# A change to a kernel

A Trainium2 kernel in raw Bass. Each change is traced through the code before it is run; then its result is given, and at the end why.

## The inputs

From the reference program:

~~~python
D_MODEL = 1024
BATCH = 1
SEQ = 512
DEPTH = 2
MLA_HEADS = 8
QK_NOPE_DIM = 64
QK_ROPE_DIM = 32
V_HEAD_DIM = 64
Q_LORA_RANK = 384
KV_LORA_RANK = 256
ROPE_THETA = 10000.0
Q_BLOCK = 128
MLA_WIDTH = MLA_HEADS * V_HEAD_DIM
POOL_WINDOWS = (2, 4, 8, 16)
POOL_GROUP_DIM = 64
POOL_WIDTH = len(POOL_WINDOWS) * POOL_GROUP_DIM
SG_HEADS = 4
SG_HEAD_DIM = 64
SG_WIDTH = SG_HEADS * SG_HEAD_DIM
SG_CHUNK = 128
D_MIX = MLA_WIDTH + POOL_WIDTH + SG_WIDTH
IN_COLS = Q_LORA_RANK + KV_LORA_RANK + QK_ROPE_DIM + POOL_WIDTH + 2 * SG_WIDTH
D_FF = -(-(8 * D_MODEL) // (3 * 256)) * 256
EPS = 1e-6
GRID_W = 64
CTX_LEN = 256
N_EVEN = (DEPTH + 1) // 2
N_ODD = DEPTH // 2
H_A = 4
DK_A = 128
DV_A = 128
H_B = 4
DK_B = 64
DV_B = 128
CONV_W = 3
CHUNK = 32
MIX_W = H_A * DV_A + H_B * DV_B
N_HEADS_C = 8
N_KV_C = 2
GROUP_C = N_HEADS_C // N_KV_C
HEAD_DIM = 128
AXIS_DIM = HEAD_DIM // 2
D_QKV_C = (N_HEADS_C + 2 * N_KV_C) * HEAD_DIM
D_FF_2 = ((8 * D_MODEL // 3 + 255) // 256) * 256
def setup_inputs(seed=0):
    out = dict(first_inputs(seed))
    for name, value in second_inputs(seed + 1).items():
        if name != "x":
            out[name + "_2"] = value
    return out
def setup_inputs(seed=0):
    import zlib
    import numpy as np
    out = dict(_drawn_inputs(seed))
    spreads = {}
    factors = {'q_norm': 8.0,
     'kv_norm': 6.834,
     'norm_g_2': 2.742,
     'hgrn_lb_2': 4.798,
     'ab_out_g_2': 8.0,
     'attn_qk_g_2': 8.0}
    for name, (base, spread) in spreads.items():
        noise = np.random.default_rng([zlib.crc32(name.encode()), seed]).standard_normal(out[name].shape)
        drawn = base * np.exp(spread * noise) if base else spread * noise
        out[name] = __import__('jax').numpy.asarray(drawn.astype(out[name].dtype))
    for name, factor in factors.items():
        out[name] = (out[name] * factor).astype(out[name].dtype)
    return out
~~~

## The kernel

This version passes the check below. Parts that the changes do not touch are left out, as marked.

~~~python
from contextlib import ExitStack, contextmanager
import numpy as np
import concourse.bass as bass
from concourse import mybir
F32 = mybir.dt.float32
F32R = mybir.dt.float32r
I32 = mybir.dt.int32
ALU = mybir.AluOpType
ACT = mybir.ActivationFunctionType
AX = mybir.AxisListType
P = 128
PICKED = 12
SIDE = 16
SHIFT = 0
T = 512
TC = 256
D = 1024
KD = D // P
DEPTH = 2
EPS = 1e-6
QL, KVL, ROPE, POOLW, SGW = 384, 256, 32, 256, 256
NH, NOPE, VD = 8, 64, 64
# ... lines 23 to 26 left out
FT = F // P
# ... lines 28 to 37 left out
    def did(self, engine, *names):
        self.n[engine] = self.n.get(engine, 0) + 1
        self.also(engine, *names)
        return 1
# ... lines 42 to 45 left out
    def at(self, engine, name, i=None):
        marks, bodies = self.known
        if not marks:
            return 1
        n, loop = marks[engine, name]
        if loop is None:
            return n
        body, times = bodies[engine, loop]
        return n + (times - 1 if i is None else i) * body
# ... lines 55 to 69 left out
    def turns(self, engine, handle, name, times, done=0):
# ... lines 71 to 78 left out
def tables():
    cols = {}
# ... lines 81 to 98 left out
    row, column = (t // 64).astype(np.float32), (t % 64).astype(np.float32)
# ... lines 100 to 112 left out
    same = s // CHUNK == q // CHUNK
# ... lines 114 to 117 left out
    place = np.zeros((P, 8, P))
# ... lines 119 to 128 left out
    at, parts = {}, []
    for name, a in cols.items():
        a = np.ascontiguousarray(a, np.float32)
        at[name] = (sum(x.shape[1] for x in parts), a.shape[1])
        parts.append(a)
    return np.concatenate(parts, axis=1), at
def build(nc, a, out, scratch, known):
    tally = Tally(known)
    did, at, now = tally.did, tally.at, tally.now
    ctx = ExitStack()
    with ctx:
        lowest = (nc.sbuf_base + 63) // 64 * 64
        top = nc.sbuf_base + nc.sbuf_bytes_remaining
        def size(shape):
            return 4 * int(np.prod(shape[1:]))
        def place(name, shape, dtype, offset):
            assert offset + size(shape) <= top, (name, offset, top)
            return nc.alloc_sbuf_tensor_at(name, list(shape), dtype, offset=offset)
        cursor = [lowest]
        def keep(name, shape, dtype=F32):
            t = place(name, shape, dtype, cursor[0])
            cursor[0] += (size(shape) + 31) // 32 * 32
            return t
        def lay(start, *wanted):
            made = []
            for name, shape, dtype in wanted:
                made.append(place(name, shape, dtype, start))
                start += (size(shape) + 63) // 64 * 64
            return (*made, start)
# ... lines 158 to 161 left out
        ncol, eps = keep("ncol", [P, 40]), keep("eps", [P, 1])
        WH1 = keep("WH1", [P, SLOT + SIDE], F32R)
        g_mix, g_ffn, g_final, rope_cols = keep("g_mix", [P, DEPTH, KD]), keep("g_ffn", [P, DEPTH, KD]), keep("g_final", [P, KD]), keep("rope_cols", [P, 4])
        WL0 = keep("WL0", [P, SLOT + SIDE], F32R)
        g_q, g_kv, g_pool = keep("g_q", [P, DEPTH, QL // P]), keep("g_kv", [P, DEPTH, KVL // P]), keep("g_pool", [P, DEPTH, 2])
        conv, g_ab = keep("conv", [P, 3, 4]), keep("g_ab", [P, KD])
        WL1 = keep("WL1", [P, SLOT + SIDE], F32R)
        cvec, squared_x, lbs, lbn = keep("cvec", [P, KD, 2]), keep("squared_x", [P, 2, 4]), keep("lbs", [P, 2, HA]), keep("lbn", [P, 2, HA])
        dec = keep("dec", [P, 2, 4])
        WH, WL = (WH0, WH1), (WL0, WL1)
        sq = keep("sq", [P, 2, T])
# ... lines 173 to 185 stand in the diff
        pool_edge, bsel, b_s, w_n, e = lay(arena, ("pool_edge", [P, 34], F32), ("bsel", [33, P], F32), ("b_s", [33, 2, P], F32), ("w_n", [P, 2, P], F32))
        assert e <= arena + size([P, 2, T])
# ... lines 188 to 194 left out
        vtok, _ = lay(end, ("vtok", [P, 4, NH * VD], F32))
        pm, pt0, send = lay(vend, ("pm", [P, 4, T], F32), ("pt0", [P, 4, T], F32))
        pt1, _ = lay(latents, ("pt1", [P, 4, T], F32))
        pt2, _ = lay(latents + size([P, 3, T]) * 2, ("pt2", [P, 4, T], F32))
        pt = (pt0, pt1, pt2)
        prow, vstage = lay(vend, ("prow", [P, 2, T + 2 * PAD], F32))
        pw, pd, vr, _ = lay(vstage, ("pw", [P, 2, T + 2 * PAD], F32), ("pd", [P, 2, T], F32), ("vr", [P, 16], F32))
        vsq, _ = lay(vstage, ("vsq", [P, 4 * SGW], F32))
        qT, kend = lay(send, ("qT", [P, NH, T], F32))
        kT, end1 = lay(kend, ("kT", [P, NH, T], F32))
        posi, posf, posn, _ = lay(send, ("posi", [P, T], I32), ("posf", [P, T], F32), ("posn", [P, T], F32))
        smx, _ = lay(end1, ("smx", [P, 4, 4], F32))
        FH, FL, silu, _ = lay(stage, ("FH", [P, QUARTERS[0], T], F32R), ("FL", [P, QUARTERS[0], T], F32R), ("silu", [P, 2, T], F32))
        w_s, w_sT, w_p, sgrow, _ = lay(stage + 76 * 1024, ("w_s", [P, 4, P], F32), ("w_sT", [P, 4, P], F32),
                                       ("w_p", [P, 2, P], F32), ("sgrow", [P, SGW], F32))
# ... lines 210 to 214 left out
        place_r, _ = lay(lasting2 - size([P, P]) - size([P, 8, P]), ("place_r", [P, 8, P], F32R))
        silu1, _ = lay(arena, ("silu1", [P, 2, T], F32))
        FH1, FL1, ctxend = lay(lasting2, ("FH1", [P, QUARTERS[0], T], F32R), ("FL1", [P, QUARTERS[0], T], F32R))
        cH, cL, ctxT1, _ = lay(lasting2, ("cH", [P, KD, TC], F32R), ("cL", [P, KD, TC], F32R), ("ctxT1", [P, KD, TC], F32))
        ctxin2, _ = lay(lasting2, ("ctxin2", [P, 2, D], F32))
        ctxin, _ = lay(stage + 76 * 1024, ("ctxin", [P, 2, D], F32))
# ... lines 221 to 305 left out
        gained, _ = lay(ctxend + 24 * 1024, ("gained", [P, 4, T], F32))
        ctxT, _ = lay(PT_.part, ("ctxT", [P, KD, TC], F32))
        ra_wk, rb_em, _ = lay(arena, ("ra_wk", [P, T], F32), ("rb_em", [P, T], F32))
# ... lines 309 to 319 left out
        j_y, j_tail = lay(j_end, ("j_y", [P, KD, T], F32))
        j_qH, _ = lay(j_end, ("j_qH", [P, NH, T], F32R))
        j_kH, c_kH, _ = lay(j_tail, ("j_kH", [P, 2, T], F32R), ("c_kH", [P, 2, TC], F32R))
        c_kL, _ = lay(arena, ("c_kL", [P, 2, TC], F32R))
        j_kL, _ = lay(lasting, ("j_kL", [P, 2, T], F32R))
        j_qL, _ = lay(lasting + size([P, 2, T]) + size([P, 4, 2 * P]), ("j_qL", [P, NH, T], F32R))
        five_rows = {"t": lay(PT_.five_at, ("t_five", [P, 5, T], F32))[0],
                     "m": lay(j_tail + size([P, 2, T]) + size([P, 2, TC]), ("m_five", [P, 5, T], F32))[0]}
        in_parts = lambda g: (j_qH[:, g, :], j_qL[:, g, :]) if g < NH else (j_kH[:, g - NH, :], j_kL[:, g - NH, :])
        PM = Pass("m", T, lasting + SHIFT)
        xin, _ = lay(latents, ("xin", [P, 4, D], F32))
        xtok, _ = lay(lasting + 28 * 1024 + SHIFT, ("xtok", [P, 4, D], F32))
        gdiag, _ = lay(arena, ("gdiag", [P, KD, P], F32))
        G = [ctx.enter_context(nc.psum_tensor(f"G{i}", [P, 512], F32)) for i in range(4)]
        pairs = [ctx.enter_context(nc.psum_tensor(name, [P, 1024], F32)) for name in ("SS", "MM")]
        S, M = ([pair[:, 512 * i:512 * i + 512] for i in range(2)] for pair in pairs)
        JOINT = [pair[:, T - TC:T + T] for pair in pairs]
# ... lines 337 to 342 stand in the diff
            return G[(i + 2) % 3]
        VALUES = (G[0], G[1], G[3], G[3])
        HALF_SLOTS = (rstd[:, 0:TC], sq[:, 0, 0:TC], sq[:, 0, TC:T], sq[:, 1, 0:TC], sq[:, 1, TC:T], rstd[:, TC:T], sq[:, 0, 0:TC], sq[:, 0, TC:T])
# ... lines 346 to 348 left out
        pe_done, act_done, dve_done = sem("pe_done"), sem("act_done"), sem("dve_done")
# ... lines 350 to 376 left out
        for name, n, cols in names:
# ... lines 378 to 395 left out
        for name, places in (("b0", (some, most, most, range(4))), ("t", (range(8),) * 3)):
# ... lines 397 to 399 left out
            flush[name, len(places) - 1] = (len(half_of) // 2 - 2, 2 if name == "b0" else 4)
# ... lines 401 to 406 left out
            return WH[c % 2][:, SIDE:SIDE + SLOT] if c in beside else WH[c % 2][:, 0:SLOT]
        def low(c):
# ... lines 409 to 415 stand in the diff
        block = ctx.enter_context(nc.Block())
        passes = {"c": (0, 0, 1), "t": (1, 0, 0), "k": (2, 1, 1), "m": (3, 1, 0)}
        def shift(p, part):
            _, l, v = passes[p]
            return lambda k: mod[:, l, part * KD + k, v:v + 1]
        UNITS = 4 * HA
        def unit(u):
            h, d, p = u // 4, u // 2 % 2, u % 2
            half = 1 - p if d else p
            return h, d, p, half, slice(half * TC, half * TC + TC)
        HEADS = (NH, NH + 1, *range(NH))
# ... lines 427 to 429 left out
        def _(sp):
# ... lines 431 to 480 left out
            def column(dst, src, loaded=consts_loaded):
                sp.dma_start(dst, src, allow_slow_non_contiguous=True).then_inc(loaded, 16)
            def small_operands_0():
                for l in range(DEPTH):
                    column(g_pool[:, l, :], a["pool_scale"][l].rearrange("(k p) -> p k", p=P), pooling_loaded)
                for l in range(DEPTH):
                    column(g_ffn[:, l, :], a["ffn_norm"][l].rearrange("(k p) -> p k", p=P))
                column(g_final[:, :], a["final_norm"].rearrange("(k p) -> p k", p=P))
                for v, name in enumerate(("c_2", "c_ctx_2")):
                    src = a[name][0] if name == "c_2" else a[name]
                    column(cvec[:, :, v:v + 1].rearrange("p k o -> p (k o)"), src.rearrange("(k p) -> p k", p=P))
# ... lines 492 to 499 stand in the diff
            def small_operands_2():
# ... lines 501 to 508 stand in the diff
                    column(conv[:, r, :], a["ab_conv_2"][0, r].rearrange("(k p) -> p k", p=P))
                column(g_ab[:, :], a["ab_out_g_2"][0].rearrange("(k p) -> p k", p=P))
                column(g_qk[:, :], a["attn_qk_g_2"][0].rearrange("r p -> p r"))
                column(gate_b[:, :], a["ab_gate_b_2"][0].rearrange("g h -> (g h)").rearrange("(p o) -> p o", o=1))
# ... lines 513 to 581 left out
        def _(pool):
            c0, n = a["at"]["ident"]
            pool.dma_start(ident[:, :], a["tables"][:, c0:c0 + n]).then_inc(early_loaded, 16)
            nc.gpsimd.memset(ones[:, :], 1.0).then_inc(pool_done, 1)
            nc.gpsimd.memset(eps[:, :], EPS).then_inc(pool_done, 1)
            def sides(l):
# ... lines 588 to 605 left out
                pool.dma_start(sgrow[:, :], a["sg_norm"][l:l + 1, :].broadcast_to([P, SGW])).then_inc(sides_loaded, 16)
# ... lines 607 to 615 left out
            pool.dma_start(posi[:, :], a["positions"][0:1, :].broadcast_to([P, T])).then_inc(turns_loaded, 16)
# ... lines 617 to 624 left out
            pool.wait_ge(pe_done, at("pe", "b1.att.scores"))
            pool.dma_start(ctxin[:, :, :], a["ctx_2"][0].rearrange("(t p) d -> p t d", p=P)).then_inc(ctx_loaded, 16)
            pool.wait_ge(pe_done, at("pe", f"b1.pv{NH // 2 - 1}"))
# ... lines 628 to 634 left out
            pool.wait_ge(pe_done, at("pe", "b1.dn.last"))
# ... lines 636 to 657 left out
        def _(act):
            def here():
                return now("act")
# ... lines 661 to 671 left out
            def square(n, k, src, fresh):
# ... lines 673 to 677 left out
                nc.scalar.activation(sq[:, k % 2, 0:src.shape[-1]], src, ACT.Square).then_inc(act_done, did("act", f"{n}.sq{k}"))
            stats_before = [None]
            def root(n, count, width, bank=M[0]):
                if n == "m.n1":
                    act.wait_ge(pe_done, at("pe", f"{n}.sq{KD - 1}"))
                    nc.scalar.activation(rstd[0:1, :], M[0][0:1, :], ACT.Copy).then_inc(act_done, did("act", f"{n}.row"))
# ... lines 684 to 691 stand in the diff
                nc.scalar.activation(ncol[:, 12:16], squared_x[:, int(n == "m"), :], ACT.Sqrt, bias=eps[:, 0:1], scale=1.0 / D)\
                    .then_inc(act_done, did("act", f"{n}.n2.root"))
                root_before[0] = f"{n}.n2.bc"
            root_before = [None]
            def added_square(n, k, src, fresh):
                fresh(k)
                if k == 0:
                    if stats_before[0]:
                        act.wait_ge(pe_done, at("pe", stats_before[0]))
                    dst = RUNNING[n][:, :] if n in RUNNING else rstd[:, 0:src.shape[-1]]
# ... lines 702 to 711 left out
            def rounded(n, K, H, free, cols=T, shift=None, k0=0, temp=ht, late=None, late_at=None, then=None):
                for k in range(k0, K):
# ... lines 714 to 718 left out
                    if shift:
                        nc.scalar.activation(H[:, k, 0:cols], scaled_rows(n, temp, k, cols), ACT.Identity, bias=shift(k)).then_inc(act_done, did("act", f"{n}.H{k}"))
# ... lines 721 to 746 left out
            def first_mixing(l):
# ... lines 748 to 798 left out
                nc.scalar.activation(vr[:, :], vr[:, :], ACT.Sqrt).then_inc(act_done, did("act", f"{n}.vr"))
# ... lines 800 to 813 left out
                for h in range(NH):
# ... lines 815 to 819 left out
                    nc.scalar.activation(kT[0:NOPE, h, :], G[(h // 2 + 3) % 4][r:r + 64, :], ACT.Copy, scale=MLA_SCALE).then_inc(act_done, did("act", f"{n}.kn{h}"))
# ... lines 821 to 1149 left out
            def latent_recurrence():
# ... lines 1151 to 1190 left out
                for u in range(UNITS + 2):
# ... lines 1192 to 1202 left out
                    if u == HA + 1:
                        act.wait_ge(dve_done, at("dve", "t.h.sums"))
                        nc.scalar.activation(ncol[:, 0:16], ncol[:, 0:16], ACT.Sqrt, bias=eps[:, 0:1], scale=1.0 / P)\
                            .then_inc(act_done, did("act", "t.h.root"))
# ... lines 1207 to 1222 left out
            def head_square(k):
# ... lines 1224 to 1226 left out
                nc.scalar.activation(rstd[:, :], PT_.qa[:, k, :], ACT.Square).then_inc(act_done, did("act", f"t.hs{k}"))
# ... lines 1228 to 1236 left out
            def row_root(h):
                act.wait_ge(act_done, here())
                nc.scalar.activation(ncol[:, 20:24], ncol[:, 16:20], ACT.Sqrt, bias=eps[:, 0:1], scale=1.0 / P).then_inc(act_done, did("act", f"t.hr{h}"))
# ... lines 1240 to 1251 left out
            def ended_square(k):
                if k == 0:
                    act.wait_ge(pe_done, at("pe", stats_before[0]))
                if k >= 6:
                    act.wait_ge(dve_done, at("dve", f"c.y2.ad{k - 5}"))
                act.wait_ge(dve_done, at("dve", f"c.down3.{k}"))
                nc.scalar.activation(HALF_SLOTS[k], PC.y2[:, k, :], ACT.Square).then_inc(act_done, did("act", f"c.y2.sq{k}"))
# ... lines 1259 to 1293 left out
            def projected(n, y, N, K, after=()):
                c = first[f"{n}.o"]
                for k in range(K):
                    act.wait_ge(pe_done, at("pe", f"{n}.o{k}"))
                    nc.scalar.activation(y[:, k, :], out_bank(n, k)[:, 0:N], ACT.Copy).then_inc(act_done, did("act", f"{n}.y{k}"))
                    if n != "c":
                        added_square(f"{n}.y1", k, y[:, k, :], lambda k: act.wait_ge(act_done, at("act", f"{n}.y{k}")))
                        if k == 0:
                            act.wait_ge(dve_done, at("dve", f"{n}.cols"))
                        if k >= 3:
                            act.wait_ge(dve_done, at("dve", f"{n}.y1.cad{k - 2}"))
                        nc.scalar.activation(five_rows[n][:, k % 2, :] if k else S[0][:, :], y[:, k, :], ACT.Square, scale=mcols[:, passes[n][0], 1, k:k + 1])\
                            .then_inc(act_done, did("act", f"{n}.y1.c{k}"))
# ... lines 1307 to 1311 left out
            def ended(n, y, N, which):
                if which == 1:
                    stats(f"{n}.y1", KD, None, None, N, k0=KD)
                else:
                    stats(f"{n}.y2", KD, lambda k: y[:, k, :], lambda k: act.wait_ge(dve_done, at("dve", f"{n}.down3.{k}")), N, k0=6)
# ... lines 1317 to 1320 left out
            def second_half(ps, x, between=iter(())):
# ... lines 1322 to 1324 left out
                feed_forward(n, ps.silu, N, between, (f"{n}.y2", lambda n, k: (ps.y2[:, k, :], lambda k: act.wait_ge(dve_done, at("dve", f"{n}.down3.{k}")))))
# ... lines 1326 to 1343 left out
            turned = lambda g: j_qc[:, g, :] if g < NH else j_kl[:, g - NH, :]
            def head(j):
# ... lines 1346 to 1349 left out
                nc.scalar.activation(turned(g), G[j % 4][:, :], ACT.Copy).then_inc(act_done, did("act", f"m.h{g}"))
            def head_squares(i, b):
                g = HEADS[2 * i + b]
                if i:
                    act.wait_ge(pe_done, at("pe", f"m.p{i - 1}.sum"))
# ... lines 1355 to 1357 left out
                nc.scalar.activation(sq[:, b, :], turned(g), ACT.Square).then_inc(act_done, did("act", f"m.nh{g}"))
            def head_high(g):
                act.wait_ge(dve_done, at("dve", f"m.rot{g}"))
                nc.scalar.activation(in_parts(g)[0], turned(g), ACT.Copy).then_inc(act_done, did("act", f"m.gH{g}"))
            for g in range(2):
                act.wait_ge(dve_done, at("dve", f"k.kn{g}"))
                nc.scalar.activation(c_kH[:, g, :], kc[:, g, :], ACT.Copy).then_inc(act_done, did("act", f"m.cH{g}"))
# ... lines 1365 to 1371 stand in the diff
                    head_squares(i, b)
                if i >= 2:
# ... lines 1374 to 1384 stand in the diff
                head_high(HEADS[NH - 4 + b])
            for k in range(4):
# ... lines 1387 to 1389 left out
            stats_before[0] = f"m.p{NH // 2}.sum"
# ... lines 1391 to 1411 left out
        def _(dve):
            V = nc.vector
            def here():
                return now("dve")
            def mean(n, cols=T):
                added_sums(n, cols)
                roots(n, cols)
                dve.wait_ge(pe_done, at("pe", f"{n}.bc"))
# ... lines 1420 to 1423 left out
            def added_sum(n, k, cols=T):
                if k:
# ... lines 1426 to 1428 left out
                    V.tensor_tensor(rstd[:, 0:cols], rstd[:, 0:cols], sq[:, k % 2, 0:cols], ALU.add).then_inc(dve_done, did("dve", f"{n}.ad{k}"))
            def roots(n, cols=T):
# ... lines 1431 to 1436 stand in the diff
            def normed(*what):
                for _ in norming(*what):
# ... lines 1439 to 1464 left out
            def modulation(c):
# ... lines 1466 to 1468 left out
                if h % 2 == 0 and h >= 4:
                    dve.wait_ge(pe_done, at("pe", f"ada.sum{h // 2 - 2}"))
# ... lines 1471 to 1484 left out
            def modulated_rows(p):
                dve.wait_ge(pe_done, at("pe", f"ada.sum{p}"))
                V.tensor_copy(acc[:, 0, 0, 0:2 * P], M[1][:, 0:2 * P]).then_inc(dve_done, did("dve", f"ada.rows{p}"))
            def modulated(p):
# ... lines 1489 to 1499 stand in the diff
                    for j in range(count):
                        t = first_tile[q] + j
# ... lines 1502 to 1537 left out
            def first_mixing(l):
# ... lines 1539 to 1541 left out
                else:
                    dve.wait_ge(act_done, at("act", "b0.n1.root"))
                    V.reciprocal(ncol[:, 0:4], rstd[:, 4:8]).then_inc(dve_done, did("dve", "b0.n1.rec"))
                    dve.wait_ge(act_done, at("act", "x.3"))
                    dve.wait_ge(pe_done, at("pe", "b0.n1.bc"))
                dve.wait_ge(gains_loaded, 16 * DEPTH)
# ... lines 1548 to 1605 left out
                V.reciprocal(vr[:, :], vr[:, :]).then_inc(dve_done, did("dve", f"{n}.vrec"))
                dve.wait_ge(act_done, at("act", f"{n}.vr"))
                v3 = vg[:, :, :].rearrange("p c (g m) -> p (c g) m", m=64)
                V.tensor_tensor(v3, v3, vr[:, :].unsqueeze(2).broadcast_to([P, 16, 64]), ALU.mult).then_inc(dve_done, did("dve", f"{n}.vn0"))
# ... lines 1610 to 1666 left out
            def bounds_low():
                dve.wait_ge(consts_loaded, 16 * CONSTS)
# ... lines 1669 to 1674 left out
            def bounds_high():
# ... lines 1676 to 1680 left out
                V.reciprocal(lbs[:, :, :], lbs[:, :, :]).then_inc(dve_done, did("dve", "lb.r"))
                dve.wait_ge(dve_done, here())
                V.tensor_tensor(lb[:, :, :], lbe[:, :, 0, :], lbs[:, :, :], ALU.mult).then_inc(dve_done, did("dve", "lb"))
# ... lines 1684 to 1692 stand in the diff
                dve.wait_ge(turns_loaded, 16 * TURNS)
                r = slice(64, 128)
# ... lines 1695 to 1711 left out
            def scaled(n, s):
                dve.wait_ge(act_done, at("act", f"{n}.exp{s}"))
                V.reciprocal(smx[:, s % 4, 3:4], smx[:, s % 4, 2:3]).then_inc(dve_done, did("dve", f"{n}.rs{s}"))
# ... lines 1715 to 1736 left out
            def context_columns():
# ... lines 1738 to 1749 left out
                dve.wait_ge(pe_done, at("pe", "c.n1.bc"))
# ... lines 1751 to 1756 left out
                dve.wait_ge(pe_done, at("pe", "b1.n2.bc"))
# ... lines 1758 to 1789 left out
                own(V.tensor_copy(place_r[:, :, :].rearrange("p a b -> p (a b)"), place_[:, :, :].rearrange("p a b -> p (a b)")), "place")
# ... lines 1791 to 2216 left out
            def latent_recurrence():
# ... lines 2218 to 2355 left out
                for s in range(UNITS + 2):
# ... lines 2357 to 2370 left out
                    if s == HA + 2:
                        dve.wait_ge(act_done, at("act", "t.h.root"))
# ... lines 2373 to 2403 left out
            def turned_head(h):
                gate = PT_.gb[:, h, :]
                dve.wait_ge(pe_done, at("pe", f"t.turned{h}"))
# ... lines 2407 to 2412 left out
            def ended_sum(k):
                dve.wait_ge(act_done, at("act", f"c.y2.sq{k}"))
                if k > 1:
                    dve.wait_ge(dve_done, at("dve", f"c.y2.ad{k - 1}"))
                V.tensor_tensor(HALF_SLOTS[0], HALF_SLOTS[0], HALF_SLOTS[k], ALU.add).then_inc(dve_done, did("dve", f"c.y2.ad{k}"))
            def key_values():
# ... lines 2419 to 2426 left out
                dve.wait_ge(pe_done, at("pe", "c.y2.bc"))
# ... lines 2428 to 2437 left out
                dve.wait_ge(pe_done, at("pe", "k.n1.bc"))
# ... lines 2439 to 2442 left out
                dve.wait_ge(act_done, at("act", "k.nk.root"))
                dve.wait_ge(dve_done, here())
                V.reciprocal(ncol[:, 0:4], M[0][:, 0:4]).then_inc(dve_done, did("dve", "k.nk.rec"))
                yield
                dve.wait_ge(pe_done, at("pe", "k.nk.bc"))
# ... lines 2448 to 2450 left out
            dve.wait_ge(pe_done, at("pe", "t.n1.bc"))
            dve.wait_ge(act_done, at("act", "ctx.5"))
            normed("t.n1", KD, lambda k: xT[:, k, :], gain("t", 0), hH, hL, T, shift("t", 0))
            latent_columns()
            recurrence = latent_recurrence()
# ... lines 2456 to 2461 stand in the diff
            normed("m.n1", KD, lambda k: xT[:, k, :], gain("m", 0), hH, hL, T, shift("m", 0))
            dve.wait_ge(axial_loaded, 16 * 3)
            turned = lambda g: j_qc[:, g, :] if g < NH else j_kl[:, g - NH, :]
            def turn(i):
                for b, bank in enumerate((M[1], S[0])):
                    g = HEADS[2 * i + b]
                    dve.wait_ge(pe_done, at("pe", f"m.swap{g}"))
                    dve.wait_ge(dve_done, here())
                    t = turned(g)
# ... lines 2471 to 2473 left out
                for b in range(2):
                    g = HEADS[2 * i + b]
                    V.tensor_tensor(turned(g), turned(g), ht[:, b, :], ALU.add).then_inc(dve_done, did("dve", f"m.rot{g}"))
            def head_low(g):
# ... lines 2478 to 2480 left out
                V.tensor_tensor(low, turned(g), high.bitcast(F32), ALU.subtract).then_inc(dve_done, did("dve", f"m.gL{g}"))
# ... lines 2482 to 2484 left out
            for i in range(NH // 2 + 1):
                if i >= 2 and i < NH // 2:
                    for b in range(2):
# ... lines 2488 to 2494 stand in the diff
                    g = HEADS[2 * i + b]
                    gq = g_qk[:, 0:1] if g < NH else g_qk[:, 1:2]
                    dve.wait_ge(pe_done, at("pe", f"m.nb{g}"))
                    V.scalar_tensor_tensor(turned(g), turned(g), gq, S[b][:, :], ALU.mult, ALU.mult).then_inc(dve_done, did("dve", f"m.hn{g}"))
            for b in range(2):
                head_low(HEADS[NH - 4 + b])
            turn(NH // 2)
            for s in range(4 * NH + 4):
# ... lines 2503 to 2517 left out
                if 1 <= s <= 4 * NH:
# ... lines 2519 to 2521 left out
                    V.reciprocal(col[:, 7:8], col[:, 4:5]).then_inc(dve_done, did("dve", f"m.rs_{q}"))
# ... lines 2523 to 2526 left out
            def last_gains():
                for k in range(KD):
                    yield
                    V.tensor_scalar(gdiag[:, k, :], ident[:, :], gain("m", 3)(k), None, ALU.mult).then_inc(dve_done, did("dve", f"gdiag{k}"))
            second_half(PM, xT, "m", j_y, last_gains())
        @block.tensor
        def _(pe):
# ... lines 2534 to 2540 left out
            def streamed(c, groups, joint=False):
# ... lines 2542 to 2548 left out
                for i, (dst, K, view, X, mark) in enumerate(groups):
                    for k in range(K):
                        last = mm(dst, view(low(c), k), X(k)[0], start=False, stop=(k == K - 1 and not (joint and i == 0)))
                    last.then_inc(pe_done, did("pe", mark))
            def opening(n, K, groups, joint=False):
# ... lines 2554 to 2556 left out
                for k in order:
                    came(n, k)
                    for i, (dst, left, right, mark) in enumerate(groups):
# ... lines 2560 to 2562 left out
                        if k == K - 1:
                            last.then_inc(pe_done, did("pe", mark))
# ... lines 2565 to 2580 left out
            AWAKE = {"b0.n1", "b0.n2", "b1.n1", "t.y1", "t.n2", "t.y2", "m.n1", "m.y1", "m.n2", "m.y2"}
            def keep_busy(n, times):
                if n in AWAKE:
                    if n == "t.n1":
# ... lines 2585 to 2595 stand in the diff
                    last.then_inc(pe_done, did("pe", mark(k)))
            def added_columns(n, K, cols=T):
                pe.wait_ge(dve_done, at("dve", f"{n}.ad{K - 2}"))
                for t in range(cols // P):
                    mm(M[0][:, t:t + 1], rstd[:, t * P:t * P + P], ones[:, 0:1], start=(t == 0), stop=False)
                pe.wait_ge(act_done, at("act", f"{n}.sq{K - 1}"))
                for t in range(cols // P):
                    last = mm(M[0][:, t:t + 1], sq[:, (K - 1) % 2, t * P:t * P + P], ones[:, 0:1], start=False, stop=(t == cols // P - 1))
                last.then_inc(pe_done, did("pe", f"{n}.sum"))
            ROWS = {"m.n1"}
            def row_sums(n, k):
                pe.wait_ge(act_done, at("act", f"{n}.sq{k}"))
                mm(M[0][0:1, :], ones[:, 0:1], sq[:, k % 2, :], start=(k == 0), stop=(k == KD - 1)).then_inc(pe_done, did("pe", f"{n}.sq{k}"))
            def row_columns(n):
# ... lines 2610 to 2612 left out
                last.then_inc(pe_done, did("pe", f"{n}.sum"))
# ... lines 2614 to 2620 left out
            def feature_sums(n, K, cols=T):
# ... lines 2622 to 2631 left out
                else:
                    column_sums(n, K, cols, M[0], 0, lambda k: f"{n}.sq{k}")
                    tally.also("pe", f"{n}.sum")
                stats_before[0] = f"{n}.rec"
# ... lines 2636 to 2642 stand in the diff
                return last
            def stats(n, K, cols=T):
                feature_sums(n, K, cols)
# ... lines 2646 to 2652 left out
            def sums(p):
# ... lines 2654 to 2664 left out
                last.then_inc(pe_done, did("pe", f"ada.sum{p}"))
            def turned_sums(p):
# ... lines 2667 to 2669 left out
                last.then_inc(pe_done, did("pe", f"ada.turned{p}"))
            def feed_forward(n, N=T, FH=FH, FL=FL, freed=(), between=iter(())):
# ... lines 2672 to 2678 left out
                for q, count in enumerate(QUARTERS):
# ... lines 2680 to 2696 left out
                    for k in range(0, KD, 2):
# ... lines 2698 to 2700 left out
                        b0 = (2 * (FT % 2) + k) % 4 if count == 4 else k % 4
# ... lines 2702 to 2721 left out
            def lowered(c, outs, count, X, lows, joint=False):
# ... lines 2723 to 2733 left out
                for i, (dst, cols, o, mark) in enumerate(outs):
                    for k in range(count):
                        last = mm(dst, part(low(c), k, cols, o), X(k)[0], start=False, stop=(k == count - 1 and not (joint and i == 0)))
                    last.then_inc(pe_done, did("pe", mark))
# ... lines 2738 to 3010 left out
            def context_recurrence():
# ... lines 3012 to 3080 left out
                def rows_b(z):
                    h, d = divmod(z, 2)
                    m, to_all, half = f"c.B{h}{d}", place_r[:, 4 * d + h, :], slice(64 * (h % 2), 64 * (h % 2) + 64)
# ... lines 3084 to 3313 left out
            def spread_head(k):
                pe.wait_ge(dve_done, at("dve", "t.h.rec"))
                pe.wait_ge(dve_done, at("dve", SCORE_READERS[SCORE_READERS.index(f"t.h{k}") - 1]))
                to_all(S[1][:, :], 4 * k).then_inc(pe_done, did("pe", f"t.hb{k}"))
            def turned_head(h):
# ... lines 3319 to 3322 left out
                last.then_inc(pe_done, did("pe", f"t.turned{h}"))
            def head_sum(k, read):
# ... lines 3325 to 3327 left out
                for t in range(4):
                    o = HEAD_COLS + 4 * k + t
                    last = mm(S[0][:, o:o + 1], rstd[:, t * P:t * P + P], ones[:, 0:1], start=True, stop=True)
                last.then_inc(pe_done, did("pe", f"t.hs{k}"))
            def gate_product():
                pe.wait_ge(act_done, at("act", "t.bg"))
                mm(S[0][:, :], gates[0:16, :], PT_.bg[0:16, :], start=True, stop=True).then_inc(pe_done, did("pe", "t.gates"))
            def ended_columns():
                pe.wait_ge(dve_done, at("dve", stats_before[0]))
                pe.wait_ge(dve_done, at("dve", f"c.y2.ad{KD - 1}"))
                for t in range(TC // P):
                    last = mm(M[0][:, t:t + 1], HALF_SLOTS[0][:, t * P:t * P + P], ones[:, 0:1], start=True, stop=True)
                last.then_inc(pe_done, did("pe", "c.y2.sum"))
                stats_before[0] = "c.y2.rec"
            def key_values():
                for _ in range(2):
                    yield
                ended_columns()
                yield
                pe.wait_ge(dve_done, at("dve", "c.y2.rec"))
                to_all(S[0][:, 0:TC], 0).then_inc(pe_done, did("pe", "c.y2.bc"))
                for _ in range(first_unit[3] - 2):
                    yield
                feature_sums("k.n1", KD, TC)
                yield
                spread_roots("k.n1", TC)
# ... lines 3354 to 3373 left out
                last.then_inc(pe_done, did("pe", "k.nk.sum"))
                stats_before[0] = "k.nk.rec"
                yield
                pe.wait_ge(dve_done, at("dve", "k.nk.rec"))
                to_all(M[1][:, :], 0).then_inc(pe_done, did("pe", "k.nk.bc"))
# ... lines 3379 to 3382 left out
            def last_out(n, c):
                k, view = KD - 1, blocks(2 * P)(1)
                for q in range(KD):
                    for j, (x, y) in enumerate(((WH, hH), (WH, hL), (WL, hH))):
                        last = mm(out_bank(n, k)[:, :], view(x[c % 2], q), y[:, q, :], start=(q == 0 and j == 0), stop=(q == KD - 1 and j == 2))
                    if q == KD - 2:
                        if stats_before[0]:
                            pe.wait_ge(dve_done, at("dve", stats_before[0]))
                        pe.wait_ge(dve_done, at("dve", f"{n}.y1.cad{KD - 2}"))
# ... lines 3392 to 3395 left out
            def fresh_columns(n):
                keep_busy(f"{n}.y1", 4)
                pe.wait_ge(act_done, at("act", f"{n}.y1.sq{KD - 1}"))
                column_of(M[0], 0, sq[:, (KD - 1) % 2, :], False, True).then_inc(pe_done, did("pe", f"{n}.y1.sum"))
                pe.wait_ge(dve_done, at("dve", f"{n}.y1.b{KD - 1}"))
                column_of(S[1], 0, five_rows[n][:, 4, :], False, False)
                pe.wait_ge(act_done, at("act", f"{n}.y1.c{KD - 1}"))
                column_of(S[1], 4, five_rows[n][:, (KD - 1) % 2, :], False, True).then_inc(pe_done, did("pe", f"{n}.y1.sums"))
                pe.wait_ge(dve_done, at("dve", f"{n}.y1.rec"))
                to_all(M[1][:, :], 0).then_inc(pe_done, did("pe", f"{n}.y1.bc"))
                keep_busy(f"{n}.n2", 8)
                pe.wait_ge(dve_done, at("dve", f"{n}.n2.rec"))
                to_all(S[0][:, :], 8).then_inc(pe_done, did("pe", f"{n}.n2.bc"))
                stats_before[0] = f"{n}.n2.rec"
            def project_out(n, N, after=()):
# ... lines 3411 to 3415 left out
                for k in range(2, KD):
# ... lines 3417 to 3421 left out
                    if k >= 4:
                        pe.wait_ge(act_done, at("act", f"{n}.y{k - 4}"))
                        if n != "c":
                            pe.wait_ge(dve_done, at("dve", f"{n}.y1.b{k - 4}"))
# ... lines 3426 to 3443 left out
            def final_sums():
# ... lines 3445 to 3453 left out
                last.then_inc(pe_done, did("pe", "fin.sum"))
            def final_spread():
                pe.wait_ge(dve_done, at("dve", "t.n1.rec"))
                to_all(M[0][:, :], 0).then_inc(pe_done, did("pe", "fin.bc"))
                to_all(M[1][:, :], 4).then_inc(pe_done, did("pe", "t.n1.bc"))
# ... lines 3459 to 3470 left out
            turned = lambda g: j_qc[:, g, :] if g < NH else j_kl[:, g - NH, :]
            def head_sums(i):
# ... lines 3473 to 3480 stand in the diff
                pe.wait_ge(dve_done, at("dve", f"m.p{i}.rec"))
# ... lines 3482 to 3488 stand in the diff
                for b, bank in enumerate((M[1], S[0])):
                    g = HEADS[2 * i + b]
                    mm(bank[:, :], swap2[:, :], turned(g), start=True, stop=True).then_inc(pe_done, did("pe", f"m.swap{g}"))
            opening("m.n1", KD, [(G[b][:, :], weights_of(c, blocks(2 * P)(b)), features(hH, hL), f"m.h{HEADS[b]}") for b in range(2)])
# ... lines 3493 to 3495 left out
            for i in range(1, last_pair + 1):
                chunk(c + i)
                for b in range(2):
                    j = 2 * i + b
                    if j >= 4:
                        pe.wait_ge(act_done, at("act", f"m.h{HEADS[j - 4]}"))
                    three(G[j % 4][:, :], KD, weights_of(c + i, blocks(2 * P)(b)), features(hH, hL)).then_inc(pe_done, did("pe", f"m.h{HEADS[j]}"))
# ... lines 3503 to 3510 left out
            for k in range(4):
                pe.wait_ge(act_done, at("act", f"m.h{HEADS[6 + k]}"))
# ... lines 3513 to 3549 left out
            for s in range(steps + 2):
                if s < steps:
                    h, i = divmod(s, 4)
                    g = h // 4
                    if s == 0:
                        pe.wait_ge(dve_done, at("dve", f"m.rs{HEADS[NH + 1]}"))
# ... lines 3556 to 3599 left out
            pe.wait_ge(dve_done, at("dve", "m.y2.rec"))
# ... lines 3601 to 3609 left out
    table, at = tables()
# ... lines 3611 to 3620 left out
    _, known = program(({}, {}))
# ... lines 3622 to 3624 left out
~~~

## The check

Each version is built for the chip and then run in the instruction-level simulator with its race detector on. The run must end, and the outputs must be finite and agree with the reference within bounds. A version can fail by a data race, a semaphore race, a deadlock, NaN or inf, wrong values, a read of memory that it has not written, or a refusal by the build. The simulator fills memory that was never written with NaN and refuses most reads of bytes that still belong to an earlier tile.

## Change 1, to the kernel above

~~~diff
--- before.py
+++ after.py
@@ -173,13 +173,14 @@
         ht = keep("ht", [P, 2, T])
         rstd = keep("rstd", [P, T])
         ident, ones = keep("ident", [P, P]), keep("ones", [P, P])
-        mod, ada_b = keep("mod", [P, DEPTH, 6 * KD, 2]), keep("ada_b", [P, DEPTH, 6 * KD, 2])
+        mod, ada_b = keep("mod", [P, DEPTH, 6 * KD, 2]), keep("ada_b", [P, DEPTH, 6 * KD])
         g_n = keep("g_n", [P, DEPTH, 4, KD])
         mcols = keep("mcols", [P, 4, 4, KD])
         lbe, lb, lb1 = keep("lbe", [P, 2, 3, HA]), keep("lb", [P, 2, HA]), keep("lb1", [P, 2, HA])
         g_qk, gate_b = keep("g_qk", [P, 2]), keep("gate_b", [16, 1])
         mlast = keep("mlast", [64, 1])
-        pick = keep("pick", [P, PICKED + 31])
+        nrow = keep("nrow", [P, P])
+        pick = place("pick", [P, PICKED + 31], F32, cursor[0])
         mids, steps = keep("mids", [P, 2, T // CHUNK + 2]), keep("steps", [P, 4, TC // CHUNK])
         arena = (cursor[0] + 127) // 256 * 256 + 128
         trig, stage = lay(arena + size([P, 2, T]), ("trig", [P, T], F32))
@@ -337,6 +338,8 @@
         IN_BANKS = {"b0.n1", "b0.n2", "b1.n1", "t.n1", "t.n2", "m.n1", "m.n2"}
         def scaled_rows(n, temp, k, cols):
             return (S[1], M[0])[k % 2][:, 0:cols] if n in IN_BANKS else temp[:, k % 2, 0:cols]
+        IN_ROWS = {f"b{l}.{i}" for l in range(DEPTH) for i in ("nq", "nkv")}
+        head_rows, _ = lay(j_tail + size([P, 2, T]) + size([P, 2, TC]), ("head_rows", [P, 2 * P], F32))
         SCORES = (*S, *M)
         RUNNING = {"t.y1": M[1], "m.y1": M[1]}
         def turned_bank(i):
@@ -409,7 +412,7 @@
             return WL[c % 2][:, SIDE:SIDE + SLOT] if c in beside else WL[c % 2][:, 0:SLOT]
         def slot(c, k, cols):
             return lambda t: t[c % 2][:, 0:k * cols].rearrange("p (k m) -> p k m", k=k)
-        CONSTS = DEPTH + 1 + 2 + 6 * DEPTH + 6 + 3 + 3
+        CONSTS = DEPTH + 1 + 2 + 5 * DEPTH + 6 + 3 + 3
         TURNS = 2 + 2 * DEPTH
         POOLING = 1 + DEPTH
         SIDES = 4 + 1 + 2 + 1
@@ -492,8 +495,7 @@
             def small_operands_1():
                 c0, n = a["at"]["pool_edge"]
                 sp.dma_start(pool_edge[:, :], a["tables"][:, c0:c0 + n]).then_inc(pooling_loaded, 16)
-                for v in range(2):
-                    column(ada_b[:, 0, :, v], a["ada_b_2"][0].rearrange("(k p) -> p k", p=P))
+                column(ada_b[:, 0, :], a["ada_b_2"][0].rearrange("(k p) -> p k", p=P))
                 for d in range(2):
                     for r in range(3):
                         column(lbe[:, d, r, :], a["hgrn_lb_2"][d, r].rearrange("(k p) -> p k", p=P))
@@ -501,8 +503,7 @@
                 for r in range(4):
                     column(g_n[:, 0, r, :], a["norm_g_2"][0, r].rearrange("(k p) -> p k", p=P))
             def small_operands_3():
-                for v in range(2):
-                    column(ada_b[:, 1, :, v], a["ada_b_2"][1].rearrange("(k p) -> p k", p=P))
+                column(ada_b[:, 1, :], a["ada_b_2"][1].rearrange("(k p) -> p k", p=P))
                 for r in range(4):
                     column(g_n[:, 1, r, :], a["norm_g_2"][1, r].rearrange("(k p) -> p k", p=P))
                 for r in range(3):
@@ -684,8 +685,12 @@
                 act.wait_ge(pe_done, at("pe", f"{n}.sum"))
                 if root_before[0]:
                     act.wait_ge(pe_done, at("pe", root_before[0]))
-                result = ncol[:, 12:12 + count] if n == "m.n1" else bank[:, 0:count]
-                nc.scalar.activation(result, bank[:, 0:count], ACT.Sqrt, bias=eps[:, 0:1], scale=1.0 / width).then_inc(act_done, did("act", f"{n}.root"))
+                if n in IN_ROWS:
+                    r = slice(0, 32 * count)
+                    nc.scalar.activation(bank[r, 0:P], bank[r, 0:P], ACT.Sqrt, bias=eps[r, 0:1], scale=1.0 / width).then_inc(act_done, did("act", f"{n}.root"))
+                else:
+                    result = ncol[:, 12:12 + count] if n == "m.n1" else bank[:, 0:count]
+                    nc.scalar.activation(result, bank[:, 0:count], ACT.Sqrt, bias=eps[:, 0:1], scale=1.0 / width).then_inc(act_done, did("act", f"{n}.root"))
                 root_before[0] = f"{n}.bc"
             def root_of_fresh(n):
                 act.wait_ge(dve_done, at("dve", f"{n}.n2.var"))
@@ -1365,7 +1370,7 @@
             for i in range(NH // 2):
                 head(2 * i)
                 if i:
-                    root(f"m.p{i - 1}", 8, P)
+                    root(f"m.p{i - 1}", 2 * P, P)
                 head(2 * i + 1)
                 hi(c + 2 + i)
                 for b in range(2):
@@ -1374,11 +1379,11 @@
                     for b in range(2):
                         head_high(HEADS[2 * (i - 2) + b])
             head(NH)
-            root(f"m.p{NH // 2 - 1}", 8, P)
+            root(f"m.p{NH // 2 - 1}", 2 * P, P)
             head_squares(NH // 2, 0)
             head(NH + 1)
             head_squares(NH // 2, 1)
-            root(f"m.p{NH // 2}", 8, P)
+            root(f"m.p{NH // 2}", 2 * P, P)
             nc.scalar.activation(jcol[:, 3, 7:8], ident[:, 0:1], ACT.Exp).then_inc(act_done, did("act", "m.exps"))
             hi(c + 2 + NH // 2)
             for b in range(2):
@@ -1431,6 +1436,10 @@
                 dve.wait_ge(act_done, at("act", f"{n}.root"))
                 if here():
                     dve.wait_ge(dve_done, here())
+                if n in IN_ROWS:
+                    r = slice(0, 32 * (cols // P))
+                    V.reciprocal(nrow[r, :], M[0][r, 0:P]).then_inc(dve_done, did("dve", f"{n}.rec"))
+                    return
                 V.reciprocal(ncol[:, 0:cols // P], ncol[:, 12:16] if n == "m.n1" else M[0][:, 0:cols // P]).then_inc(dve_done, did("dve", f"{n}.rec"))
                 if n == "m.n1":
                     V.tensor_copy(squared_x[:, 1, :], M[0][:, 0:4]).then_inc(dve_done, did("dve", "m.n1.kept"))
@@ -1489,11 +1498,12 @@
                 l = piece(p)[0]
                 pe_name = f"ada.turned{p}"
                 dve.wait_ge(pe_done, at("pe", pe_name))
-                by_block = lambda t: t[:, l, :, :].rearrange("p (b h c) v -> p c v h b", h=2, c=2)
+                by_block = mod[:, l, :, :].rearrange("p (b h c) v -> p c v h b", h=2, c=2)
+                bias = ada_b[:, l, :].rearrange("p (b h c) -> p c h b", h=2, c=2)
                 for c in range(2):
                     turned = S[1][:, c * P:c * P + P].rearrange("p (v h b) -> p v h b", v=2, h=2)
                     for v in range(2):
-                        V.tensor_tensor(by_block(mod)[:, c, v], turned[:, v, :, 0:PICKED], by_block(ada_b)[:, c, v], ALU.add)\
+                        V.tensor_tensor(by_block[:, c, v], turned[:, v, :, 0:PICKED], bias[:, c], ALU.add)\
                             .then_inc(dve_done, did("dve", f"ada.mod{l}"))
             def feed_forward(n, total, N=T, FH=FH, FL=FL, silu=silu, fresh=False, between=iter(()), last=None):
                 for q, count in enumerate(QUARTERS):
@@ -1684,9 +1694,11 @@
                 dve.wait_ge(dve_done, here())
                 V.tensor_scalar(lb1[:, :, :], lb[:, :, :], -1.0, 1.0, ALU.mult, ALU.add).then_inc(dve_done, did("dve", "lb1"))
                 V.tensor_scalar(lbn[:, :, :], lb[:, :, :], -1.0, None, ALU.add).then_inc(dve_done, did("dve", "lbn"))
-            V.memset(pick[:, :], 0.0).then_inc(dve_done, did("dve", "pick.0"))
-            dve.wait_ge(dve_done, here())
-            V.memset(pick[:, PICKED - 1:PICKED], 1.0).then_inc(dve_done, did("dve", "pick"))
+            def pattern(n):
+                V.memset(pick[:, :], 0.0).then_inc(dve_done, did("dve", f"{n}.pick.0"))
+                dve.wait_ge(dve_done, here())
+                V.memset(pick[:, PICKED - 1:PICKED], 1.0).then_inc(dve_done, did("dve", f"{n}.pick"))
+            pattern("b0")
             def turning():
                 TURN = 2 * np.pi
                 HIGH = 6.28125
@@ -2456,6 +2468,7 @@
             next(recurrence)
             context_feed_forward(recurrence)
             latent_heads()
+            pattern("t")
             second_half(PT_, xT, "t", PT_.y, key_values())
             columns("m", range(4))
             mean("m.n1")
@@ -2488,7 +2501,7 @@
                         head_low(HEADS[2 * (i - 2) + b])
                 dve.wait_ge(act_done, at("act", f"m.p{i}.root"))
                 dve.wait_ge(dve_done, here())
-                V.reciprocal(ncol[:, 0:8], M[0][:, 0:8]).then_inc(dve_done, did("dve", f"m.p{i}.rec"))
+                V.reciprocal(head_rows[:, :], M[0][:, 0:2 * P]).then_inc(dve_done, did("dve", f"m.p{i}.rec"))
                 if i:
                     turn(i - 1)
                 for b in range(2):
@@ -2585,11 +2598,22 @@
                         pe.wait_ge(act_done, at("act", "ctx.7"))
                     for _ in range(times):
                         mm(S[0][:, 0:P], ident[:, :], ident[:, :], start=True, stop=True)
+            def rows_added(bank, o, rows, cols, start, stop):
+                for g in range(cols // P):
+                    last = mm(bank[32 * g:32 * g + 32, o:o + P], ones[:, 0:32], rows[:, g * P:g * P + P], start=start, stop=stop)
+                return last
+            def rows_to_all(dst, rows, o=0):
+                for g in range(dst.shape[-1] // P):
+                    last = mm(dst[:, g * P:g * P + P], ident[:, 32 * g:32 * g + 1].broadcast_to([P, P]), rows[:, o:o + P], start=True, stop=True)
+                return last
             def column_sums(n, K, cols, bank, col, mark):
                 for k in range(K):
                     if k:
                         keep_busy(n, 1)
                     pe.wait_ge(act_done, at("act", mark(k)))
+                    if n in IN_ROWS:
+                        rows_added(bank, 0, sq[:, k % 2, :], cols, k == 0, k == K - 1).then_inc(pe_done, did("pe", mark(k)))
+                        continue
                     for t in range(cols // P):
                         last = mm(bank[:, col + t:col + t + 1], sq[:, k % 2 if K > 1 else col // (cols // P) % 2, t * P:t * P + P], ones[:, 0:1],
                                   start=(k == 0 and t == 0), stop=(k == K - 1 and t == cols // P - 1))
@@ -2636,7 +2660,7 @@
             def spread_roots(n, cols=T):
                 keep_busy(n, 2)
                 pe.wait_ge(dve_done, at("dve", f"{n}.rec"))
-                to_all(M[1][:, 0:cols], 0).then_inc(pe_done, did("pe", f"{n}.bc"))
+                (rows_to_all(M[1][:, 0:cols], nrow) if n in IN_ROWS else to_all(M[1][:, 0:cols], 0)).then_inc(pe_done, did("pe", f"{n}.bc"))
             def to_all(dst, col):
                 for t in range(dst.shape[-1] // P):
                     last = mm(dst[:, t * P:t * P + P], ncol[:, col + t:col + t + 1].broadcast_to([P, P]), ident[:, :], start=True, stop=True)
@@ -3473,8 +3497,7 @@
                 pe.wait_ge(dve_done, at("dve", stats_before[0]))
                 for b in range(2):
                     pe.wait_ge(act_done, at("act", f"m.nh{HEADS[2 * i + b]}"))
-                    for t in range(4):
-                        last = mm(M[0][:, 4 * b + t:4 * b + t + 1], sq[:, b, t * P:t * P + P], ones[:, 0:1], start=True, stop=True)
+                    last = rows_added(M[0], b * P, sq[:, b, :], T, True, True)
                 last.then_inc(pe_done, did("pe", f"m.p{i}.sum"))
                 stats_before[0] = f"m.p{i}.rec"
             def head_roots(i):
@@ -3482,7 +3505,7 @@
                 if i:
                     pe.wait_ge(dve_done, at("dve", f"m.rs{HEADS[2 * i - 1]}"))
                 for b in range(2):
-                    to_all(S[b][:, :], 4 * b).then_inc(pe_done, did("pe", f"m.nb{HEADS[2 * i + b]}"))
+                    rows_to_all(S[b][:, :], head_rows, b * P).then_inc(pe_done, did("pe", f"m.nb{HEADS[2 * i + b]}"))
                 tally.also("pe", f"m.p{i}.bc")
             def swap(i):
                 pe.wait_ge(dve_done, at("dve", f"m.hn{HEADS[2 * i + 1]}"))
~~~

### Trace

1. Hunks in order.
- `ada_b` loses its last dim of 2; `nrow` [P,P] is kept; `pick` is placed at `cursor[0]` without advancing the cursor.
- `IN_ROWS` names b0/b1 `.nq`, `.nkv`; `head_rows` [P,256] is laid where `m_five` starts.
- `CONSTS`: `6 * DEPTH` becomes `5 * DEPTH`; one `ada_b` load per layer instead of two.
- ACT `root`: a row form on `bank[r, 0:P]`; head roots use count 256.
- DVE `roots`: reciprocal into `nrow`; `modulated` reads `bias[:, c]`.
- The `pick` memsets become `pattern(n)`, called for "b0" and "t"; marks renamed.
- DVE head reciprocal writes `head_rows`.
- PE: `rows_added`, `rows_to_all` used in `column_sums`, `spread_roots`, `head_sums`, `head_roots`.

2. Semaphore count. The old `6 * DEPTH` = 12 is 2 `ada_b` loads plus 4 `g_n` loads per layer. The new code has 1 + 4 = 5 per layer, 10 in all, and `CONSTS` falls from 29 to 27, the two loads removed. The count agrees.

3. `ada_b` shapes. `by_block[:, c, v]` is [P, 2, 12], since 48 = b·2·2 gives b = 12 = `PICKED`. `bias[:, c]` is [P, 2, 12] from the same (b h c) split. Both v copies held the same data before, so values are unchanged. One input is PSUM (`S[1]`), the other SBUF starting at partition 0, which is legal.

4. Space. `ada_b` goes from 768 to 384 bytes (−384). `pick` was 43·4 = 172, rounded to 192, now not counted (−192). `nrow` adds 512. The cursor moves by −64, so `arena` stays or drops by 256; nothing grows.

5. Where `pick` lands. It spans `cursor[0]` to +172. `mids` is kept next at the same offset: with `CHUNK` = 32 it is 2·18·4 = 144 bytes, rounded to 160. `steps` starts at +160. So `pick` columns 0..35 overlay `mids`, and columns 40..42 overlay the first 12 bytes of `steps`. The lines that write and read `mids` and `steps`, and those that read `pick`, are left out.

6. Marks. The mark `"pick"` no longer exists; the new ones are `b0.pick` and `t.pick`. An unchanged `at("dve", "pick")` would fail the lookup `marks[engine, name]` on the second pass. No hunk edits such a wait, and no printed line holds one. Whether the PE reader of `pick` waited on that mark or on later DVE marks is in omitted lines; the printed text shows no failing lookup.

7. First `pattern("b0")` stands where the old memsets stood, with the same two increments and the same wait between them. It owns the bytes first; the recurrences come later in the DVE stream.

8. Second `pattern("t")`. Question: is the memset ordered after the recurrence's use of those bytes? It follows `context_feed_forward(recurrence)` and `latent_heads()` on DVE. Its first line is `V.memset(pick[:, :], 0.0)` with no wait of its own before it. The printed DVE lines of the stretch before it wait on `act "t.h.root"` and `pe f"t.turned{h}"`, and ACT's `t.h.root` itself waits on `dve "t.h.sums"`; such waits cover earlier DVE work transitively, though the last accesses to `mids` and `steps` are not printed. A `pick` read between the first `mids` write and `pattern("t")` would read another tensor's bytes; the placement of the modulation pieces in that window is also not printed. Readers after `pattern("t")` have no wait on `t.pick` added, so they rest on later `dve_done` values, which count in order on that one queue. The suspicion stays open without a printed fault.

9. `rows_added` accumulation for `nq` (K = 3, T = 512). For k = 0, g = 0..3 write `M[0][0:32]`, `[32:64]`, `[64:96]`, `[96:128]`, columns 0:128, each with `start=True`. The stationary operand is `ones[:, 0:32]` (128×32), the moving one `sq[:, k % 2, g*128:...]`. The Trainium skill, "PSUM — Partial Sum Buffer", states that `first_mm` clears bits only in the quadrants the matmul writes, so g = 1 does not clear g = 0. For k = 1 and 2 each quadrant accumulates on set bits. The same page allows different column tiles into one bank on disjoint partitions; all four use the full 128 rows, so no row-tile conflict arises. The Trainium skill, "TensorE: Matmul & The Clock Gate", gives output starts 0/32/64/96 as column tiles and reports 4×4 packing; its remark on a quadrant-3 fault concerns the `xbus_sel` table, a small risk for g = 3. The increment sits on the last matmul, and that page says matmuls finish in order.

10. Root and reciprocal in rows. With count = 4, `r` = 0:128; every partition and columns 0:128 of `M[0]` were written in step 9. The count passed by the caller is in omitted lines; the old path used it as `cols // P` columns, matching `ncol[:, 0:cols // P]`. ACT waits on `{n}.sum`, DVE on `{n}.root`. The write to `nrow` for `nkv` follows the PE read for `nq`: ACT waits on `root_before[0]` = `nq.bc` before the root, and DVE waits on that root.

11. `rows_to_all`. `ident[:, 32g]` broadcast gives lhsT[k, m] = 1 for k = 32g, so out[m, n] = `nrow[32g, n]`, the value of token g·128 + n, on every partition. All 128 rows of `nrow` are finite reciprocals, so 0·x gives no NaN. A broadcast stationary operand has the same form as in `to_all`. Each matmul has start and stop with disjoint columns; data stays when bits clear.

12. Heads. For pair i, b = 0 writes `M[0]` columns 0:128 and b = 1 columns 128:256, all four quadrants, single matmuls. The root with count 256 takes the `else` branch: `bank[:, 0:256]` in place, all written. DVE reciprocal reads the same range into `head_rows`. `rows[:, b*128 : +128]` selects head b. The overwrite of `head_rows` at i+1 waits on root i+1, which waits on `m.p{i}.bc`, set by `tally.also` on the last spread matmul. The next sum waits on `m.p{i}.rec` through `stats_before`.

13. `head_rows` bytes. It starts at `j_tail` + 4096 + 2048, just past `c_kH`, and aliases the first 1024 bytes of `five_rows["m"]`. `m_five` is written in `projected` and the `m.y1` steps, after waits on `m.o{k}`, which follow the last `m.nb` on PE. The first write to `head_rows` comes after `m.n1`, which depends on the end of pass "t" and `key_values()`. An earlier tenant of that region still live at that point (such as `kc` or values of the context) cannot be placed, because `j_end` is defined in omitted lines.

14. Weighing. Counts, shapes, PSUM flags and the waits on `nrow` and `head_rows` all close as far as the lines are printed. The open items are the overlay of `pick` on `mids`/`steps` (steps 5, 8), the renamed mark (step 6), the output at partition 96 (step 9), the caller's count (step 10) and an earlier tenant under `head_rows` (step 13); none is shown to fail. The riskiest new access is the memset in `pattern("t")`, placed after `latent_heads()`, whose wait `dve.wait_ge(pe_done, at("pe", f"t.turned{h}"))` puts it behind the recurrence. The forecast is a pass, with a race or a stale read on `pick` as the main alternative.

Verdict before the run: it passes the check (chance of passing: 62 in 100).

### Result

The version passed the check. It also gave the right result on a Trainium2 chip.

## Why change 1 passed

A near version failed with a data race:

~~~text
PsumBankConflict: PSUM bank conflict (core 0): PE WRITE(MM) and the earlier PE WRITE(MM) both use PSUM bank 7, partitions 0-31, and nothing orders them: the earlier instruction is PE instruction #267 and engine PE is only synchronized with PE instructions through #234. PSUM collision: two Tensor Engine matmuls from different row tiles (stationary operands at SBUF partitions 0 and 32, tiling mode 32x128) write the same PSUM bank quadrant (partitions 0-127 and 0-127) without ordering. The PE array runs different row tiles of one tiling mode concurrently; on trn2 this is NRT error 1004 (PSUM_COLLISION) at 4 or more fp32 columns per matmul and silently wrong sums at 1-2 columns.
[cut]
~~~

From that version to this one (the hunks that bear on the fault; 4 others are left out):

~~~diff
--- before.py
+++ after.py
@@ -2605,5 +2605,5 @@
             def rows_to_all(dst, rows, o=0):
                 for g in range(dst.shape[-1] // P):
-                    last = mm(dst[:, g * P:g * P + P], ones[32 * g:32 * g + 1, 0:P], rows[32 * g:32 * g + 1, o:o + P], start=True, stop=True)
+                    last = mm(dst[:, g * P:g * P + P], ident[:, 32 * g:32 * g + 1].broadcast_to([P, P]), rows[:, o:o + P], start=True, stop=True)
                 return last
             def column_sums(n, K, cols, bank, col, mark):
~~~

The weak spot is `rows_to_all`, which issues four matmuls back to back into one PSUM bank (`M[1]` or `S[b]`) with no wait between them, each writing all 128 partitions.

The near version picked row 32g by slicing partitions: `ones[32 * g:32 * g + 1, 0:P]` against `rows[32 * g:32 * g + 1, o:o + P]`. The operands then start at partitions 0, 32, 64, 96, so each g is a different row tile. The message names this: stationary operands at partitions 0 and 32, tiling mode 32x128, bank 7, instruction #267 unordered; the pair is likely g = 0 and g = 1 of one call. Their columns are disjoint, but the message counts by bank quadrant. The Trainium skill, "PSUM — Partial Sum Buffer", agrees: different row tiles may not access one bank at once, while different column tiles on disjoint partitions may.

This version selects the row with `ident[:, 32 * g:32 * g + 1].broadcast_to([P, P])` against `rows[:, o:o + P]`. Both operands span 128 partitions from 0, so all four matmuls use the full rows. That form multiplies every row by 0 or 1, so every row must be finite: `rows_added` fills all four quadrants through `ones[:, 0:32]`, and its outputs are column tiles.

The trace in hindsight. Steps 9 and 11 carried the forecast: step 9 applied the row-tile rule to `rows_added`, and step 11 checked values and finiteness in `rows_to_all`. Step 11 did not apply the row-tile rule there, where the near version broke, and step 14 ranked the `pick` memset as riskiest instead.

The result settles the open doubts: the renamed mark (step 6) broke no lookup, the overlay of `pick` on `mids` and `steps` (steps 5, 8) and the alias under `head_rows` (step 13) raised no report, and the output at partition 96 (step 9) gave right values on the chip. Steps 5, 6, 8, 10 and 13 rested on left-out lines.

To carry over. When a change issues several matmuls into one PSUM bank with no wait between them, check the start partition and the tiling mode of each stationary operand: slices starting at 0, 32, 64, 96 are different row tiles and, in one tiling mode, collide in a shared bank quadrant even on disjoint columns. A full-height selector column avoids that, but then every row of the moving operand must be written and finite.
